# Start-up parameter loads split between the Activation and Sync queues, and the opening weight loads of each expert layer reordered around the crowded branch

A Trainium2 kernel in raw Bass, reviewed for correctness before it was run.

## The reference

~~~python
import math, functools
import jax, jax.numpy as jnp
from jax import lax
import numpy as np
D_MODEL = 1024
BATCH = 1
SEQ = 512
DEPTH = 2
DEC_BATCH = 1
DEC_SEQ = 32
PAST_LEN = 256
CHUNK = 64
Q_BLOCK = 128
HEAD_DIM = 64
ROPE_THETA = 10000.0
NORM_EPS = 1e-6
NEG_INF = -1e30
POOL_WINDOWS = (2, 4, 8, 16)
POOL_GROUPS = len(POOL_WINDOWS)
POOL_DIM = D_MODEL // 2
POOL_GROUP_DIM = POOL_DIM // POOL_GROUPS
POOL_HIST = max(POOL_WINDOWS) - 1
DSA_HEADS = (D_MODEL // 2) // HEAD_DIM
DSA_KV_HEADS = 2
DSA_TOPK = 256
IDX_HEADS = 4
IDX_DIM = 64
SB_HEADS = (D_MODEL // 2) // HEAD_DIM
DIFF_HEADS = (D_MODEL // 2) // (2 * HEAD_DIM)
MOE_GROUPS = 4
MOE_EXPERTS_PER_GROUP = 4
MOE_EXPERTS = MOE_GROUPS * MOE_EXPERTS_PER_GROUP
MOE_TOPK_INNER = 2
MOE_HIDDEN = D_MODEL // 2
N_EVEN = (DEPTH + 1) // 2
N_ODD = DEPTH // 2
EVEN_WIDTHS = (POOL_DIM, DSA_HEADS * HEAD_DIM, DSA_KV_HEADS * HEAD_DIM, DSA_KV_HEADS * HEAD_DIM,
               IDX_HEADS * IDX_DIM, IDX_DIM, IDX_HEADS)
EVEN_IN = sum(EVEN_WIDTHS)
EVEN_MIX = POOL_DIM + DSA_HEADS * HEAD_DIM
ODD_WIDTHS = (SB_HEADS * HEAD_DIM,) * 3 + (DIFF_HEADS * 2 * HEAD_DIM,) * 3
ODD_IN = sum(ODD_WIDTHS)
ODD_MIX = SB_HEADS * HEAD_DIM + DIFF_HEADS * 2 * HEAD_DIM
kernel_name = 'hybrid_stream_pool_dsa_stickbreak_diff_hmoe'
def _split_points(widths):
    return [int(v) for v in np.cumsum(widths)[:-1]]
def rmsnorm(x, g):
    xf = x.astype(jnp.float32)
    y = xf * lax.rsqrt(jnp.mean(xf * xf, axis=-1, keepdims=True) + NORM_EPS)
    return (y * g.astype(jnp.float32)).astype(x.dtype)
def rope(x, pos):
    half = x.shape[-1] // 2
    inv = ROPE_THETA ** (-jnp.arange(half, dtype=jnp.float32) / half)
    ang = pos.astype(jnp.float32)[:, None] * inv[None, :]
    shape = (1, pos.shape[0]) + (1,) * (x.ndim - 3) + (half,)
    cos, sin = jnp.cos(ang).reshape(shape), jnp.sin(ang).reshape(shape)
    xf = x.astype(jnp.float32)
    x1, x2 = xf[..., :half], xf[..., half:]
    return jnp.concatenate([x1 * cos - x2 * sin, x2 * cos + x1 * sin], axis=-1).astype(x.dtype)
def chunk_end(pos):
    return (pos // CHUNK + 1) * CHUNK
def sweep_queries(fn, q_args, q_pos):
    tq = q_pos.shape[0]
    if tq <= Q_BLOCK or tq % Q_BLOCK != 0:
        return fn(*q_args, q_pos)
    nb = tq // Q_BLOCK
    blocks = tuple(jnp.moveaxis(a.reshape((a.shape[0], nb, Q_BLOCK) + a.shape[2:]), 1, 0) for a in q_args)
    out = lax.map(lambda xs: fn(*xs), blocks + (q_pos.reshape(nb, Q_BLOCK),))
    out = jnp.moveaxis(out, 0, 1)
    return out.reshape((out.shape[0], tq) + out.shape[3:])
def pool_mix(u_ext, pos, w_pool, pool_scale):
    t = pos.shape[0]
    cs = jnp.cumsum(u_ext.astype(jnp.float32), axis=1)
    cs = jnp.pad(cs, ((0, 0), (1, 0), (0, 0)))
    u_new = u_ext[:, POOL_HIST:].astype(jnp.float32)
    outs = []
    for g, win in enumerate(POOL_WINDOWS):
        c0, c1 = g * POOL_GROUP_DIM, (g + 1) * POOL_GROUP_DIM
        hi = cs[:, POOL_HIST + 1:, c0:c1]
        lo = cs[:, POOL_HIST + 1 - win:POOL_HIST + 1 - win + t, c0:c1]
        cnt = jnp.minimum(pos + 1, win).astype(jnp.float32)[None, :, None]
        d = ((hi - lo) / cnt - u_new[..., c0:c1]).astype(u_ext.dtype)
        outs.append(d @ w_pool[g])
    return jnp.concatenate(outs, axis=-1) * pool_scale
def dsa_attend(q, qi, wi, q_pos, *, k, v, ki, k_pos, n_sel):
    b, tq, h, dh = q.shape
    g = k.shape[2]
    s_idx = jax.nn.relu(jnp.einsum('bthd,bsd->bths', qi, ki).astype(jnp.float32))
    s_idx = jnp.einsum('bths,bth->bts', s_idx, wi.astype(jnp.float32))
    lim = chunk_end(q_pos)
    adm = k_pos[None, :] < lim[:, None]
    s_idx = jnp.where(adm[None], s_idx, NEG_INF)
    _, sel = lax.top_k(s_idx, n_sel)
    valid = k_pos[sel] < lim[None, :, None]
    ks = jax.vmap(lambda kb, ib: kb[ib])(k, sel)
    vs = jax.vmap(lambda vb, ib: vb[ib])(v, sel)
    qg = q.reshape(b, tq, g, h // g, dh)
    sc = jnp.einsum('btgrd,btkgd->btgrk', qg, ks).astype(jnp.float32) * dh ** -0.5
    sc = jnp.where(valid[:, :, None, None, :], sc, NEG_INF)
    p = jax.nn.softmax(sc, axis=-1)
    o = jnp.einsum('btgrk,btkgd->btgrd', p.astype(vs.dtype), vs)
    return o.reshape(b, tq, h * dh)
def sb_attend(q, q_pos, *, k, v, k_pos):
    b, tq, h, dh = q.shape
    z = jnp.einsum('bthd,bshd->bhts', q, k).astype(jnp.float32) * dh ** -0.5
    causal = (k_pos[None, :] < q_pos[:, None])[None, None]
    lb = jnp.where(causal, jax.nn.log_sigmoid(-z), 0.0)
    suffix = lax.cumsum(lb, axis=3, reverse=True) - lb
    a = jnp.where(causal, jnp.exp(jax.nn.log_sigmoid(z) + suffix), 0.0)
    o = jnp.einsum('bhts,bshd->bthd', a.astype(v.dtype), v)
    return o.reshape(b, tq, h * dh)
def diff_attend(q, q_pos, *, k, v, k_pos, lam, gain, out_scale):
    b, tq, h, _, dh = q.shape
    sc = jnp.einsum('bthcd,bshcd->bhcts', q, k).astype(jnp.float32) * dh ** -0.5
    mask = k_pos[None, :] < chunk_end(q_pos)[:, None]
    p = jax.nn.softmax(jnp.where(mask, sc, NEG_INF), axis=-1)
    a = p[:, :, 0] - lam * p[:, :, 1]
    o = jnp.einsum('bhts,bshe->bthe', a.astype(v.dtype), v).astype(jnp.float32)
    o = o * lax.rsqrt(jnp.mean(o * o, axis=-1, keepdims=True) + NORM_EPS) * gain.astype(jnp.float32) * out_scale
    return o.astype(v.dtype).reshape(b, tq, h * 2 * dh)
def even_mixer(hn, pos, pool_hist, k_hist, v_hist, ki_hist, w_in, w_pool, pool_scale, w_out):
    b, t, _ = hn.shape
    u, q, k, v, qi, ki, wi = jnp.split(hn @ w_in, _split_points(EVEN_WIDTHS), axis=-1)
    q = rope(q.reshape(b, t, DSA_HEADS, HEAD_DIM), pos)
    k = rope(k.reshape(b, t, DSA_KV_HEADS, HEAD_DIM), pos)
    v = v.reshape(b, t, DSA_KV_HEADS, HEAD_DIM)
    qi = rope(qi.reshape(b, t, IDX_HEADS, IDX_DIM), pos)
    ki = rope(ki, pos)
    wi = wi * (IDX_HEADS * IDX_DIM) ** -0.5
    u_ext = jnp.concatenate([pool_hist, u], axis=1)
    a_out = pool_mix(u_ext, pos, w_pool, pool_scale)
    k_all = jnp.concatenate([k_hist, k], axis=1)
    v_all = jnp.concatenate([v_hist, v], axis=1)
    ki_all = jnp.concatenate([ki_hist, ki], axis=1)
    n_keys = k_all.shape[1]
    attend = functools.partial(dsa_attend, k=k_all, v=v_all, ki=ki_all,
                               k_pos=jnp.arange(n_keys, dtype=jnp.int32), n_sel=min(DSA_TOPK, n_keys // 4))
    b_out = sweep_queries(attend, (q, qi, wi), pos)
    y = jnp.concatenate([a_out, b_out], axis=-1) @ w_out
    return y, u_ext[:, -POOL_HIST:], k, v, ki
def odd_mixer(hn, pos, sbk_hist, sbv_hist, dk_hist, dv_hist, w_in, diff_lambda, diff_subln, w_out, lam_init):
    b, t, _ = hn.shape
    sq, sk, sv, dq, dk, dv = jnp.split(hn @ w_in, _split_points(ODD_WIDTHS), axis=-1)
    sq = sq.reshape(b, t, SB_HEADS, HEAD_DIM)
    sk = sk.reshape(b, t, SB_HEADS, HEAD_DIM)
    sv = sv.reshape(b, t, SB_HEADS, HEAD_DIM)
    dq = rope(dq.reshape(b, t, DIFF_HEADS, 2, HEAD_DIM), pos)
    dk = rope(dk.reshape(b, t, DIFF_HEADS, 2, HEAD_DIM), pos)
    dv = dv.reshape(b, t, DIFF_HEADS, 2 * HEAD_DIM)
    sk_all = jnp.concatenate([sbk_hist, sk], axis=1)
    sv_all = jnp.concatenate([sbv_hist, sv], axis=1)
    dk_all = jnp.concatenate([dk_hist, dk], axis=1)
    dv_all = jnp.concatenate([dv_hist, dv], axis=1)
    k_pos = jnp.arange(sk_all.shape[1], dtype=jnp.int32)
    lp = diff_lambda.astype(jnp.float32)
    lam = jnp.exp(jnp.sum(lp[0] * lp[1])) - jnp.exp(jnp.sum(lp[2] * lp[3])) + lam_init
    c_out = sweep_queries(functools.partial(sb_attend, k=sk_all, v=sv_all, k_pos=k_pos), (sq,), pos)
    d_out = sweep_queries(functools.partial(diff_attend, k=dk_all, v=dv_all, k_pos=k_pos, lam=lam,
                                            gain=diff_subln, out_scale=1.0 - lam_init), (dq,), pos)
    y = jnp.concatenate([c_out, d_out], axis=-1) @ w_out
    return y, sk, sv, dk, dv
def hier_moe(x, w_group, b_group, w_expert, b_expert, w1, w3, w2):
    n = x.shape[0]
    g_logits = (x @ w_group).astype(jnp.float32) + b_group.astype(jnp.float32)
    g_sel = jnp.argmax(g_logits, axis=-1)
    g_hot = jax.nn.one_hot(g_sel, MOE_GROUPS, dtype=jnp.float32)
    g_gate = jnp.sum(jax.nn.softmax(g_logits, axis=-1) * g_hot, axis=-1, keepdims=True)
    e_logits = jnp.einsum('nd,gde->nge', x, w_expert).astype(jnp.float32) + b_expert.astype(jnp.float32)
    e_logits = jnp.sum(e_logits * g_hot[:, :, None], axis=1)
    top_v, top_i = lax.top_k(e_logits, MOE_TOPK_INNER)
    top_w = jax.nn.softmax(top_v, axis=-1) * g_gate
    inner = jnp.sum(jax.nn.one_hot(top_i, MOE_EXPERTS_PER_GROUP, dtype=jnp.float32) * top_w[..., None], axis=1)
    gate = (g_hot[:, :, None] * inner[:, None, :]).reshape(n, MOE_EXPERTS).astype(x.dtype)
    y = jnp.zeros_like(x)
    for e in range(MOE_EXPERTS):
        hid = jax.nn.silu(x @ w1[e]) * (x @ w3[e])
        y = y + gate[:, e:e + 1] * (hid @ w2[e])
    return y
def setup_inputs(seed: int = 0) -> dict:
    key = jax.random.key(seed)
    ks = iter(jax.random.split(key, 40))
    def nrm(shape, scale=1.0):
        return jax.random.normal(next(ks), shape, jnp.float32) * scale
    def gain(shape):
        return 1.0 + nrm(shape, 0.1)
    return {
        'x_prompt': nrm((BATCH, SEQ, D_MODEL)),
        'x_sample': nrm((DEC_BATCH, DEC_SEQ, D_MODEL)),
        'cache_pool': nrm((N_EVEN, DEC_BATCH, POOL_HIST, POOL_DIM)),
        'cache_dsa_k': nrm((N_EVEN, DEC_BATCH, PAST_LEN, DSA_KV_HEADS, HEAD_DIM)),
        'cache_dsa_v': nrm((N_EVEN, DEC_BATCH, PAST_LEN, DSA_KV_HEADS, HEAD_DIM)),
        'cache_idx_k': nrm((N_EVEN, DEC_BATCH, PAST_LEN, IDX_DIM)),
        'cache_sb_k': nrm((N_ODD, DEC_BATCH, PAST_LEN, SB_HEADS, HEAD_DIM)),
        'cache_sb_v': nrm((N_ODD, DEC_BATCH, PAST_LEN, SB_HEADS, HEAD_DIM)),
        'cache_diff_k': nrm((N_ODD, DEC_BATCH, PAST_LEN, DIFF_HEADS, 2, HEAD_DIM)),
        'cache_diff_v': nrm((N_ODD, DEC_BATCH, PAST_LEN, DIFF_HEADS, 2 * HEAD_DIM)),
        'norm_mix': gain((DEPTH, D_MODEL)),
        'norm_ffn': gain((DEPTH, D_MODEL)),
        'norm_final': gain((D_MODEL,)),
        'w_in_even': nrm((N_EVEN, D_MODEL, EVEN_IN), D_MODEL ** -0.5),
        'w_pool': nrm((N_EVEN, POOL_GROUPS, POOL_GROUP_DIM, POOL_GROUP_DIM), POOL_GROUP_DIM ** -0.5),
        'pool_scale': gain((N_EVEN, POOL_DIM)),
        'w_out_even': nrm((N_EVEN, EVEN_MIX, D_MODEL), EVEN_MIX ** -0.5),
        'w_in_odd': nrm((N_ODD, D_MODEL, ODD_IN), D_MODEL ** -0.5),
        'diff_lambda': nrm((N_ODD, 4, HEAD_DIM), 0.1),
        'diff_subln': gain((N_ODD, 2 * HEAD_DIM)),
        'w_out_odd': nrm((N_ODD, ODD_MIX, D_MODEL), ODD_MIX ** -0.5),
        'moe_w_group': nrm((DEPTH, D_MODEL, MOE_GROUPS), D_MODEL ** -0.5),
        'moe_b_group': nrm((DEPTH, MOE_GROUPS), 0.01),
        'moe_w_expert': nrm((DEPTH, MOE_GROUPS, D_MODEL, MOE_EXPERTS_PER_GROUP), D_MODEL ** -0.5),
        'moe_b_expert': nrm((DEPTH, MOE_GROUPS, MOE_EXPERTS_PER_GROUP), 0.01),
        'moe_w1': nrm((DEPTH, MOE_EXPERTS, D_MODEL, MOE_HIDDEN), D_MODEL ** -0.5),
        'moe_w3': nrm((DEPTH, MOE_EXPERTS, D_MODEL, MOE_HIDDEN), D_MODEL ** -0.5),
        'moe_w2': nrm((DEPTH, MOE_EXPERTS, MOE_HIDDEN, D_MODEL), MOE_HIDDEN ** -0.5),
    }
def reference(x_prompt, x_sample, cache_pool, cache_dsa_k, cache_dsa_v, cache_idx_k, cache_sb_k, cache_sb_v,
              cache_diff_k, cache_diff_v, norm_mix, norm_ffn, norm_final, w_in_even, w_pool, pool_scale,
              w_out_even, w_in_odd, diff_lambda, diff_subln, w_out_odd, moe_w_group, moe_b_group,
              moe_w_expert, moe_b_expert, moe_w1, moe_w3, moe_w2):
    b, t, d = x_prompt.shape
    bd, td, _ = x_sample.shape
    past = cache_dsa_k.shape[2]
    dt = x_prompt.dtype
    pos_p = jnp.arange(t, dtype=jnp.int32)
    pos_s = past + jnp.arange(td, dtype=jnp.int32)
    h_p, h_s = x_prompt, x_sample
    pool_p, dsak_p, dsav_p, idxk_p, sbk_p, sbv_p, dfk_p, dfv_p = [], [], [], [], [], [], [], []
    pool_s, dsak_s, dsav_s, idxk_s, sbk_s, sbv_s, dfk_s, dfv_s = [], [], [], [], [], [], [], []
    for l in range(DEPTH):
        i = l // 2
        if l % 2 == 0:
            ew = (w_in_even[i], w_pool[i], pool_scale[i], w_out_even[i])
            y, pt, k, v, ki = even_mixer(
                rmsnorm(h_p, norm_mix[l]), pos_p, jnp.zeros((b, POOL_HIST, POOL_DIM), dt),
                jnp.zeros((b, 0, DSA_KV_HEADS, HEAD_DIM), dt), jnp.zeros((b, 0, DSA_KV_HEADS, HEAD_DIM), dt),
                jnp.zeros((b, 0, IDX_DIM), dt), *ew)
            h_p = h_p + y
            pool_p.append(pt); dsak_p.append(k); dsav_p.append(v); idxk_p.append(ki)
            y, pt, k, v, ki = even_mixer(rmsnorm(h_s, norm_mix[l]), pos_s, cache_pool[i], cache_dsa_k[i],
                                         cache_dsa_v[i], cache_idx_k[i], *ew)
            h_s = h_s + y
            pool_s.append(pt); dsak_s.append(k); dsav_s.append(v); idxk_s.append(ki)
        else:
            lam_init = 0.8 - 0.6 * math.exp(-0.3 * l)
            ow = (w_in_odd[i], diff_lambda[i], diff_subln[i], w_out_odd[i], lam_init)
            y, sk, sv, dk, dv = odd_mixer(
                rmsnorm(h_p, norm_mix[l]), pos_p,
                jnp.zeros((b, 0, SB_HEADS, HEAD_DIM), dt), jnp.zeros((b, 0, SB_HEADS, HEAD_DIM), dt),
                jnp.zeros((b, 0, DIFF_HEADS, 2, HEAD_DIM), dt), jnp.zeros((b, 0, DIFF_HEADS, 2 * HEAD_DIM), dt), *ow)
            h_p = h_p + y
            sbk_p.append(sk); sbv_p.append(sv); dfk_p.append(dk); dfv_p.append(dv)
            y, sk, sv, dk, dv = odd_mixer(rmsnorm(h_s, norm_mix[l]), pos_s, cache_sb_k[i], cache_sb_v[i],
                                          cache_diff_k[i], cache_diff_v[i], *ow)
            h_s = h_s + y
            sbk_s.append(sk); sbv_s.append(sv); dfk_s.append(dk); dfv_s.append(dv)
        mw = (moe_w_group[l], moe_b_group[l], moe_w_expert[l], moe_b_expert[l], moe_w1[l], moe_w3[l], moe_w2[l])
        h_p = h_p + hier_moe(rmsnorm(h_p, norm_ffn[l]).reshape(b * t, d), *mw).reshape(b, t, d)
        h_s = h_s + hier_moe(rmsnorm(h_s, norm_ffn[l]).reshape(bd * td, d), *mw).reshape(bd, td, d)
    y_prompt = rmsnorm(h_p, norm_final)
    y_sample = rmsnorm(h_s, norm_final)
    return (y_prompt, y_sample,
            jnp.stack(pool_p), jnp.stack(dsak_p), jnp.stack(dsav_p), jnp.stack(idxk_p),
            jnp.stack(sbk_p), jnp.stack(sbv_p), jnp.stack(dfk_p), jnp.stack(dfv_p),
            jnp.stack(pool_s), jnp.stack(dsak_s), jnp.stack(dsav_s), jnp.stack(idxk_s),
            jnp.stack(sbk_s), jnp.stack(sbv_s), jnp.stack(dfk_s), jnp.stack(dfv_s))
_drawn_inputs = setup_inputs
def setup_inputs(seed=0):
    import zlib
    import numpy as np
    out = dict(_drawn_inputs(seed))
    spreads = {}
    factors = {'moe_b_expert': 3.501}
    for name, (base, spread) in spreads.items():
        noise = np.random.default_rng([zlib.crc32(name.encode()), seed]).standard_normal(out[name].shape)
        drawn = base * np.exp(spread * noise) if base else spread * noise
        out[name] = __import__('jax').numpy.asarray(drawn.astype(out[name].dtype))
    for name, factor in factors.items():
        out[name] = (out[name] * factor).astype(out[name].dtype)
    return out
~~~

## The kernel before

This version passed the check below.

Parts that the change does not touch are left out, as marked.

~~~python
import concourse.bass as bass
from concourse import mybir
from contextlib import ExitStack
F32 = mybir.dt.float32
U32 = mybir.dt.uint32
I32 = mybir.dt.int32
ALU = mybir.AluOpType
ACT = mybir.ActivationFunctionType
AX_X = mybir.AxisListType.X
P = 128
DM = 1024
KC = DM // P
SEQ, DEC, PAST = 512, 32, 256
NT = 5
ROWS = [P] * 4 + [DEC]
NTOK = SEQ + DEC
NKEY = SEQ + PAST + DEC
HD = 64
CHUNK = 64
HIST = 15
WINDOWS = (2, 4, 8, 16)
UEXT = HIST + SEQ + HIST + DEC
USAM = HIST + SEQ + HIST
PROMPT_SEL, SAMPLE_SEL = 128, 72
KIW = 68
NE = 16
FH = 512
CAP = 96
EPS = 1e-6
NEG = -1e30
TAKEN = -3e38
LAM_INIT = 0.8 - 0.6 * 0.7408182206817179
C_COS, C_SIN, C_ID, C_CHUNK, C_CAUSAL, C_RCNT, C_IOTA, C_TOKEN, C_EPS = 0, 160, 320, 448, 960, 1472, 1536, 1632, 1637
C_N = 1638
S_U, S_Q, S_KV = 0, 1, 2
SB_K, SB_V, SB_Q = 1, 2, 0
DF_K, DF_V, DF_Q = 4, 1, 2
OUT_EVEN, OUT_ODD = (0, 4), (0, 4)
W1, W3, W2 = (1, 3), (2, 5), (0, 4)
def tok(t):
    return slice(P * t, P * t + ROWS[t])
# ... lines 42 to 47 left out
HEADS = {"dsa": 8, "sb": 8, "diff": 4}
LN_EXP_SET = 6
LAG = 2
ITEMS = {"dsa": ("kv", "ki", "q", "kT", "qiT", "qT", "ix0", "ix1", "ix2", "ix3"),
# ... lines 52 to 191 left out
def stream_kernel(nc, x_prompt, x_sample, cache_pool, cache_dsa_k, cache_dsa_v, cache_idx_k, cache_sb_k,
                  cache_sb_v, cache_diff_k, cache_diff_v, norm_mix, norm_ffn, norm_final, w_in_even, w_pool,
                  pool_scale, w_out_even, w_in_odd, diff_lambda, diff_subln, w_out_odd, moe_w_group,
                  moe_b_group, moe_w_expert, moe_b_expert, moe_w1, moe_w3, moe_w2, constants,
                  y_prompt, y_sample, pool_p, dsak_p, dsav_p, idxk_p, sbk_p, sbv_p, dfk_p, dfv_p,
                  pool_s, dsak_s, dsav_s, idxk_s, sbk_s, sbv_s, dfk_s, dfv_s):
    steps = schedule()
    plan = bank_plan(steps)
    NB = 6
    number = {key: i for i, (key, _) in enumerate(plan)}
    reader = dict(plan)
    rank, last_rank = {}, {"act": 0, "dve": 0}
# ... lines 204 to 207 left out
    with ctx:
        def sb(name, shape, dt=F32):
            return ctx.enter_context(nc.sbuf_tensor(name, shape, dt))
        def sem(name):
            return ctx.enter_context(nc.semaphore(name))
        h = sb("h", [P, NT, DM])
        normed = sb("normed", [P, NT * DM])
        xT = sb("xT", [P, KC, NTOK])
        slot = sb("slot", [P, 6, 4096])
        const = sb("const", [P, C_N])
        params = sb("params", [P, 664])
# ... lines 219 to 224 left out
        ident = const[:, C_ID:C_ID + P]
        g_norm = params[:, 0:32].rearrange("p (n k) -> p n k", n=4)
        w_router = params[:, 32:352].rearrange("p (l k n) -> p l k n", l=2, k=KC)
        b_router = params[:, 352:392].rearrange("p (l n) -> p l n", l=2)
        scale_pool = params[:, 392:396]
        gain_diff = params[:, 396:397]
        gain_out = params[:, 397:398]
        lam_in = params[:, 400:656]
        lam_dot = params[:, 656:658]
        lam_exp = params[:, 658:660]
# ... lines 235 to 266 left out
        ropeB = area(512)
        lo, hi = slot[:, 3, :], slot[:, 5, :]
        crow = lo[:, 0:1024].rearrange("p (b n) -> p b n", b=2)
        score = lo[:, 1024:2048].rearrange("p (r n) -> p r n", r=2)
# ... lines 271 to 294 left out
        gsilu = arena[:, 4608:4992]
        ghid = arena[:, 5120:5888].rearrange("p (r m n) -> p r m n", r=2, m=4)
        yrow = arena[:, 5888:7936].rearrange("p (r d) -> p r d", r=2)
        first_y = normed[:, :].rearrange("p (t d) -> p t d", t=NT)
        second_y = arena[:, 0:5120].rearrange("p (t d) -> p t d", t=NT)
        upto = arena[:, 8000:8128]
        ones = arena[:, 8128:8256]
        chosen = arena[:, 8256:8416].rearrange("p (c n) -> p c n", c=2)
        mask = arena[:, 8416:8496]
        place = arena[:, 8496:8576]
        spot = arena[:, 8576:8656]
        picked = arena[:, 8656:8816].rearrange("p (c n) -> p c n", c=2)
        at_place = arena[:, 8816:9776].rearrange("p (c n) -> p c n", c=2 * NT)
        token_at = arena[:, 9776:9936].rearrange("p (c n) -> p c n", c=2 * NT)
        place_c = arena[:, 9936:9946]
        spot_c = arena[:, 9946:9956]
        most = arena[:, 9956:9957]
        tokens_of = arena[:, 9960:9976].bitcast(U32)
        y_rows = arena[:, 9976:9986].bitcast(U32)
        most_int = arena[:, 9988:9989].bitcast(I32)
        xn_of = [(slot[:, 1, 0:3 * DM] if n in (1, 3) else lo[:, 1024:4096]).rearrange("p (r d) -> p r d", r=3)
                 for n in range(5)]
        junk_of = [slot[:, 1, 3 * DM:4 * DM] if n in (1, 3) else hi[:, 0:DM] for n in range(5)]
        fin = normed[:, :].rearrange("p (t d) -> p t d", t=NT)
        gfin = slot[:, 0, 0:DM]
        lam_tmp = crow[:, 1, 0:HD]
        histrow = ropeA
        poolout = ropeB
        bank = ctx.enter_context(nc.psum_tensor("bank", [P, 8, 512], F32))
        x_dram = [nc.dram_tensor(f"normed_rows{l}", [NTOK, DM], F32, kind="Internal").ap() for l in range(2)]
        y_dram = [nc.dram_tensor(f"expert_rows{l}", [NE * CAP, DM], F32, kind="Internal").ap()
                  for l in range(2)]
        x_in = [sem(f"x_in{t}") for t in range(NT)]
        const_in = sem("const_in")
        gains_in = sem("gains_in")
        small_in = sem("small_in")
        slot_in = [sem(f"slot{s}_in") for s in range(6)]
        kiw_in = sem("kiw_in")
        wpool_in = sem("wpool_in")
        hist_in = sem("hist_in")
        krow_in = sem("krow_in")
        vrow_in = sem("vrow_in")
        w13_in = [[sem(f"{q}_w13_in{l}") for q in ("even", "odd")] for l in range(2)]
        w2_in = [[sem(f"{q}_w2_in{l}") for q in ("even", "odd")] for l in range(2)]
        gfin_in = sem("gfin_in")
        bank_filled = sem("bank_filled")
        bank_read = {"act": sem("bank_read_act"), "dve": sem("bank_read_dve")}
        out_filled = sem("out_filled")
        out_read = sem("out_read")
        squared = sem("squared")
        root_ready = sem("root_ready")
        xn_ready = sem("xn_ready")
        zeros_set = sem("zeros_set")
        rope_out = sem("rope_out")
        index_ready = sem("index_ready")
        abs_ready = sem("abs_ready")
        soft_ready = sem("soft_ready")
        tail_ready = sem("tail_ready")
        expo_in = sem("expo_in")
        exp_done = sem("exp_done")
        prob_ready = sem("prob_ready")
        osq_ready = sem("osq_ready")
        ors_ready = sem("ors_ready")
        sums_ready = sem("sums_ready")
        pooled_ready = sem("pooled_ready")
        lam_dots = sem("lam_dots")
        lam_exps = sem("lam_exps")
        out_rows = sem("out_rows")
        out_vals = sem("out_vals")
# ... lines 364 to 374 left out
        xg_in = [[sem(f"xg_in{l}{r}") for r in range(3)] for l in range(2)]
        xg_turned = [sem(f"xg_turned{l}") for l in range(2)]
        xgT_ready = [sem(f"xgT_ready{l}") for l in range(2)]
        up_done = [sem(f"up_done{l}") for l in range(2)]
# ... lines 379 to 403 left out
        MECHS = ("dsa", "sb", "diff")
        tiles_before = {m: NT * i for i, m in enumerate(MECHS)}
        heads_before = {"dsa": 0, "sb": 8 * NT, "diff": 16 * NT}
        maps_before = heads_before
        def head_no(mech, t, hd):
            return heads_before[mech] + t * HEADS[mech] + hd
        def map_no(mech, t, hd, c):
            n = 2 if mech == "diff" else 1
            return maps_before[mech] + (t * HEADS[mech] + hd) * n + c
        heads = [(m, "pT", t, hd) for m in MECHS for t in range(NT) for hd in range(HEADS[m])]
        def xn(n, t):
            return xn_of[n][:, t % 3, :]
        def rope_no(mech, t, part):
            return (0 if mech == "dsa" else 2 * NT) + 2 * t + part
        def rows2d(ap):
            return ap.rearrange("a b s g d -> (a b s) (g d)")
        @block.sync
        def _(sp):
            sp.dma_start(h[:, 0, :], x_prompt[0, 0:P]).then_inc(x_in[0], 16)
            sp.dma_start(const[:, :], constants).then_inc(const_in, 16)
            for t in range(1, 4):
                sp.dma_start(h[:, t, :], x_prompt[0, P * t:P * t + P]).then_inc(x_in[t], 16)
            sp.dma_start(h[0:DEC, 4, :], x_sample[0]).then_inc(x_in[4], 16)
            w_even = w_in_even[0].rearrange("(p k) n -> p k n", k=KC)
            for s, c in ((S_U, 0), (S_KV, 1024), (S_Q, 512)):
                sp.dma_start(slot[:, s, :].rearrange("p (k n) -> p k n", k=KC), w_even[:, :, c:c + 512])\
                  .then_inc(slot_in[s], 16)
                if s == S_U:
                    sp.dma_start(histrow[0:HIST, :], cache_pool[0, 0]).then_inc(hist_in, 16)
                    sp.dma_start(kiw, w_even[:, :, 1536:1536 + KIW]).then_inc(kiw_in, 16)
            sp.dma_start(wpool, w_pool[0].rearrange("g c n -> c g n")).then_inc(wpool_in, 16)
            ck = crow[:, :, 0:256].rearrange("p b (g u d) -> p b g u d", g=2, u=2)
            for b in range(2):
                for u in range(2):
                    sp.dma_start(ck[:, b, :, u, :], cache_dsa_k[0, 0, P * b:P * b + P]).then_inc(krow_in, 16)
                    sp.dma_start(crow[:, b, 256 + HD * u:256 + HD * u + HD],
                                 cache_idx_k[0, 0, P * b:P * b + P]).then_inc(krow_in, 16)
                sp.dma_start(vdsa[:, 4 + b, :], cache_dsa_v[0, 0, P * b:P * b + P]
                             .rearrange("p g d -> p (g d)")).then_inc(vrow_in, 16)
            def w_out_load(w, slots, waits):
                for j in range(2):
                    waits[j]()
                    sp.dma_start(slot[:, slots[j], :].rearrange("p (k n) -> p k n", k=4),
                                 w[0].rearrange("(k p) n -> p k n", p=P)[:, 4 * j:4 * j + 4, :])\
                      .then_inc(slot_in[slots[j]], 16)
            w_out_load(w_out_even, OUT_EVEN, (lambda: sp.wait_ge(bank_filled, number[("us",)] + 1),
                                              lambda: None))
            def w13_load(l, e, par, first=None):
                for w, s in ((moe_w3, W3), (moe_w1, W1)):
                    if first:
                        first(s[par])
                    sp.dma_start(slot[:, s[par], :].rearrange("p (k n) -> p k n", k=KC),
                                 w[l, e].rearrange("(p k) n -> p k n", k=KC)).then_inc(w13_in[l][par], 16)
            def w2_load(l, e, par, first=None):
                if first:
                    first(W2[par])
                sp.dma_start(slot[:, W2[par], :].rearrange("p (k n) -> p k n", k=4),
                             moe_w2[l, e].rearrange("(k p) n -> p k n", p=P)).then_inc(w2_in[l][par], 16)
            def experts(l, first, then=()):
                for par in range(2):
                    w13_load(l, par, par, first)
                    w2_load(l, par, par, first)
                full = crowded(sp, l)
                with sp.If(full):
                    with sp.Fori(0, NE // 2 - 1) as i:
                        for par in range(2):
                            sp.wait_ge(moe_y[l], (2 * i + par + 1) * NT)
                            w13_load(l, 2 * i + 2 + par, par)
                            w2_load(l, 2 * i + 2 + par, par)
                    sp.wait_ge(moe_y[l], NE * NT)
                    for load in then:
                        load()
                with sp.Else():
                    with sp.Fori(0, NE // 2 - 1) as i:
                        for par in range(2):
                            sp.wait_ge(up_done[l], 2 * i + par + 1)
                            w13_load(l, 2 * i + 2 + par, par)
                            sp.wait_ge(down_done[l], 2 * i + par + 1)
                            w2_load(l, 2 * i + 2 + par, par)
                    sp.wait_ge(up_done[l], NE - 1)
                    for load in then[0:2]:
                        load()
                    sp.wait_ge(down_done[l], NE - 1)
                    for load in then[2:]:
                        load()
                    sp.wait_ge(down_done[l], NE)
            def mixer_left(layer, mech, freed):
                def wait(s):
                    key = freed.get(s)
                    sp.wait_ge(bank_filled, number[key] + 1)
                    if s == 1:
                        n = 2 * layer + 1
                        sp.wait_ge(bank_filled, number[("xT", n, NT - 1, 1)] + 1)
                        all_x_stored(sp, layer)
                    if s in (3, 5):
                        sp.wait_ge(out_read, tiles_before[mech] + NT)
                        taken(sp, (mech, "oT", NT - 1))
                return wait
            def odd_load(s, c, then):
                if then:
                    sp.wait_ge(bank_filled, number[then] + 1)
                sp.dma_start(slot[:, s, :].rearrange("p (k n) -> p k n", k=KC),
                             w_in_odd[0].rearrange("(p k) n -> p k n", k=KC)[:, :, 512 * c:512 * c + 512])\
                  .then_inc(slot_in[s], 16)
            left = ("y", 0, NT - 1, 1)
            experts(0, mixer_left(0, "dsa", {1: ("dsa", "q", 4), 2: ("dsa", "kv", 4), 0: left, 4: left,
                                             3: left, 5: left}),
                    (lambda: odd_load(SB_K, 1, None), lambda: odd_load(SB_V, 2, None),
# ... lines 512 to 532 left out
            experts(1, mixer_left(1, "diff", {1: ("diff", "v", 4), 2: ("diff", "q", 4), 0: left, 4: left,
                                              3: left, 5: left}))
            sp.dma_start(gfin, norm_final.partition_broadcast(P)).then_inc(gfin_in, 16)
            for t in range(NT):
                sp.wait_ge(fin_ready, t + 1)
# ... lines 538 to 544 left out
        def _(pe):
# ... lines 546 to 553 left out
            def weights(s, n=KC):
                return slot[:, s, :].rearrange("p (k n) -> p k n", k=n)
            def step_T(n, t):
                pe.wait_ge(xn_ready, NT * n + t + 1)
# ... lines 558 to 573 left out
            def transposes(key, srcs, r):
                b = fill(key)
                for i, s in enumerate(srcs):
                    last = nc.tensor.transpose(b[0:s.shape[1], P * i:P * i + r], s, ident[0:r, 0:r])
                last.then_inc(bank_filled, 1)
# ... lines 579 to 643 left out
            def step_A(mech, g):
# ... lines 645 to 665 left out
                if 0 <= g - LAG < NT * count:
# ... lines 667 to 669 left out
                    pe.wait_ge(prob_ready, n + 1)
                    for i, (_, kr) in enumerate(key_blocks(t)):
                        last = nc.tensor.transpose(b[0:kr, P * i:P * i + r],
                                                   prob[0:r, n % 2, P * i:P * i + kr], ident[0:r, 0:r])
                    last.then_inc(bank_filled, 1)
                if 0 <= g - LAG - 1 < NT * count:
# ... lines 676 to 691 left out
                    out = bank[:, NB + tile % 2, :]
                    for i, (vb, kr) in enumerate(blocks):
                        last = nc.tensor.matmul(out[0:r, w * hd:w * hd + w], probT[0:kr, n % 2, i, 0:r],
                                                vals[0:kr, vb, c:c + w], start=(i == 0),
# ... lines 696 to 736 left out
            def step_R(l, t):
                b = fill(("router", l, t))
                xT_ready(2 * l + 1, t)
                for k in range(KC):
                    last = nc.tensor.matmul(b[0:ROWS[t], 0:20], xT[:, k, tok(t)], w_router[:, l, k, :],
                                            start=(k == 0), stop=(k == KC - 1))
                last.then_inc(bank_filled, 1)
# ... lines 744 to 764 left out
            def experts(l):
# ... lines 766 to 769 left out
                full = crowded(pe, l)
                with pe.If(full):
                    all_tokens(l)
                with pe.Else():
                    own_tokens(l)
            def turn_rows(l, e, r3, par):
# ... lines 776 to 778 left out
                for k in range(KC):
                    last = nc.tensor.transpose(bank[:, k // 4, CAP * (k % 4):CAP * (k % 4) + CAP],
                                               xg[0:CAP, r3, :].rearrange("r (p k) -> r k p", k=KC)[:, k, :],
                                               ident[0:CAP, 0:CAP])
                last.then_inc(xg_turned[l], 1)
            def up(l, e, par):
                pe.wait_ge(w13_in[l][par], 32 * (e // 2) + 32)
                pe.wait_ge(xgT_ready[l], e + 1)
                if e >= 2:
                    pe.wait_ge(ghid_done[l], e - 1)
                for w, b in ((W1, 2 + 2 * par), (W3, 3 + 2 * par)):
                    for m in range(4):
                        for k in range(KC):
# ... lines 792 to 815 left out
            def all_tokens(l):
                with pe.Fori(0, NE // 2) as i:
                    for par in range(2):
                        expert_body(l, 2 * i + par, i, par)
            def expert_body(l, n, pairs, par):
                pe.wait_ge(w13_in[l][par], 32 * pairs + 32)
                pe.wait_ge(y_added[l], NT * n + 1)
                for m in range(4):
                    if m >= 2:
                        pe.wait_ge(silu_done[l], 4 * n + (m - 1))
                        pe.wait_ge(hid_done[l], 4 * n + (m - 1))
                    for w, first, done in ((W1, 4 * (m % 2), moe_g[l]), (W3, 4 * (m % 2) + 2, moe_u[l])):
                        for k in range(KC):
                            for s in range(2):
                                last = nc.tensor.matmul(bank[:, first + s, 0:NTOK // 2],
                                                        weights(w[par])[:, k, P * m:P * m + P],
                                                        xT[:, k, NTOK // 2 * s:NTOK // 2 * (s + 1)],
# ... lines 833 to 868 left out
        def _(act):
# ... lines 870 to 1010 left out
            def step_U(g):
                for key, lo_, hi_ in ((("dsa", "a", g), 0, SEQ), (("dsa", "as", g), SEQ, NTOK)):
                    b = filled(act, key)
                    read(nc.scalar.activation(mixT[:, g, lo_:hi_], b[:, 0:hi_ - lo_], ACT.Copy,
                                              scale=scale_pool[:, g:g + 1]))
            def router(l):
                act.wait_ge(route_in, l + 1)
                nc.scalar.activation(r_exp, r_arg, ACT.Exp).then_inc(route_exp, 1)
            def all_tokens(l):
                with act.Fori(0, NE // 2) as i:
                    for par in range(2):
                        n = 2 * i + par
# ... lines 1023 to 1037 left out
                if e >= 2:
                    act.wait_ge(y_stored[l][e % 2], 16 * (e // 2))
                nc.scalar.copy(yrow[0:CAP, e % 2, :].rearrange("p (j n) -> p j n", j=2), bank[0:CAP, 6:8, :])\
                  .then_inc(yrow_ready[l], 1)
                act.wait_ge(yrow_ready[l], e + 1)
                act.dma_start(y_dram[l][CAP * e:CAP * e + CAP, :], yrow[0:CAP, e % 2, :])\
                   .then_inc(y_stored[l][e % 2], 16)
            def experts(l):
                full = crowded(act, l)
                with act.If(full):
                    all_tokens(l)
                with act.Else():
                    for e in range(NE):
                        own_silu(l, e)
                        if e > 0:
                            own_rows(l, e - 1)
                    own_rows(l, NE - 1)
            def step_u():
                for f in range(4):
                    b = filled(act, ("u", f))
                    read(nc.scalar.copy(uT[:, f, HIST:HIST + SEQ], b))
                b = filled(act, ("us",))
                read(nc.scalar.copy(uT[:, :, USAM:UEXT], b[:, 0:4 * DEC].rearrange("p (f n) -> p f n", f=4)))
                b = filled(act, ("hist",))
                read(nc.scalar.copy(uT[:, :, HIST + SEQ:USAM],
                                    b[:, 0:64].rearrange("p (f n) -> p f n", f=4)[:, :, 0:HIST]))
                for key, dst, row in ((("pool_p",), pool_p, poolout), (("pool_s",), pool_s, histrow)):
                    b = filled(act, key)
                    read(nc.scalar.copy(row[0:HIST, :], b[0:HIST, :]))
                    taken(act, key)
                    act.dma_start(dst[0, 0], row[0:HIST, :]).then_inc(out_pool, 16)
            def step_lambda():
                act.wait_ge(lam_dots, 1)
                nc.scalar.activation(lam_exp, lam_dot, ACT.Exp).then_inc(lam_exps, 1)
            for n, g in enumerate((norm_mix[0], norm_ffn[0], norm_mix[1], norm_ffn[1])):
                act.dma_start(g_norm[:, n, :], g.rearrange("(p k) -> p k", k=KC)).then_inc(gains_in, 16)
            with nc.allow_non_contiguous_dma(reason="a few columns of parameters"):
                act.dma_start(scale_pool, pool_scale[0].rearrange("(g p) -> p g", p=P)).then_inc(small_in, 16)
                act.dma_start(gain_diff, diff_subln[0].rearrange("(p a) -> p a", a=1)).then_inc(small_in, 16)
                for l in range(2):
                    act.dma_start(w_router[:, l, :, 0:4], moe_w_group[l].rearrange("(p k) n -> p k n", k=KC))\
                       .then_inc(small_in, 16)
                    for g in range(4):
                        act.dma_start(w_router[:, l, :, 4 + 4 * g:8 + 4 * g],
                                      moe_w_expert[l, g].rearrange("(p k) n -> p k n", k=KC))\
                           .then_inc(small_in, 16)
            for l in range(2):
                act.dma_start(b_router[:, l, 0:4], moe_b_group[l].partition_broadcast(P)).then_inc(small_in, 16)
                act.dma_start(b_router[:, l, 4:20], moe_b_expert[l].rearrange("g n -> (g n)")
                              .partition_broadcast(P)).then_inc(small_in, 16)
            act.dma_start(lam_in, diff_lambda[0].rearrange("a n -> (a n)").partition_broadcast(P))\
               .then_inc(small_in, 16)
            act.wait_ge(const_in, 16)
            for kind, *a in steps:
                if kind == "N":
                    step_N(*a)
                elif kind == "u":
                    step_u()
                elif kind == "P":
                    step_P(*a)
                elif kind == "A":
                    step_A(*a)
                elif kind == "F":
                    step_F(*a)
                elif kind == "O":
                    step_O(*a)
                elif kind == "Ub":
                    if a[0] == 0:
                        act.wait_ge(small_in, 16 * SMALL_LOADS)
                    step_U(*a)
                elif kind == "router":
                    router(*a)
                elif kind == "experts":
                    experts(*a)
                    log_and_exp_table()
                elif kind == "lambda":
                    step_lambda()
        @block.vector
        def _(dve):
            chain = [0]
            tt = nc.vector.tensor_tensor
            def link(ins):
                chain[0] += 1
                ins.then_inc(dve_step, 1)
                dve.wait_ge(dve_step, chain[0])
            def read(ins, key):
# ... lines 1124 to 1150 left out
            def step_T(n, t):
                r = ROWS[t]
                for j in range(2):
                    key = ("xT", n, t, j)
                    b = filled(dve, key)[:, :].rearrange("p (k n) -> p k n", k=4)[:, :, 0:r]
                    g = g_norm[:, n, 4 * j:4 * j + 4].unsqueeze(2).broadcast_to([P, 4, r])
                    read(tt(xT[:, 4 * j:4 * j + 4, tok(t)], b, g, ALU.mult), key)
            def rope_products(bank_ap, t, c, n, at_):
# ... lines 1159 to 1339 left out
            def step_R(l, t):
                key = ("router", l, t)
                r = ROWS[t]
                read(tt(logits[0:r, t, :], filled(dve, key)[0:r, 0:20], b_router[0:r, l, :], ALU.add), key)
            def router(l):
                dve.wait_ge(out_rows, 16 * (2 * NT if l == 0 else 4 * NT))
# ... lines 1346 to 1426 left out
            def all_tokens(l):
                with dve.Fori(0, NE // 2) as i:
                    for par in range(2):
                        n = 2 * i + par
# ... lines 1431 to 1445 left out
            def own_turned(l, e):
                dve.wait_ge(xg_turned[l], e + 1)
                if e >= 2:
                    dve.wait_ge(up_done[l], e - 1)
                g = g_norm[:, 2 * l + 1, :].rearrange("p (b k) -> p b k", b=2).unsqueeze(3)\
                    .broadcast_to([P, 2, 4, CAP])
                tt(xgT[:, e % 2].rearrange("p (b k) n -> p b k n", b=2),
# ... lines 1453 to 1459 left out
                   bank[:, 3 + 2 * (e % 2), 0:4 * CAP], ALU.mult).then_inc(ghid_done[l], 1)
            def own_tokens(l):
                own_turned(l, 0)
                for e in range(NE):
                    if e + 1 < NE:
                        own_turned(l, e + 1)
                    own_hid(l, e)
            def step_C(l, t):
                r = ROWS[t]
                dve.wait_ge(picked_in[l][t], 32)
                for c, y in ((0, first_y), (1, second_y)):
                    w = (route[:, 250:255], route[:, 255:260])[c]
                    nc.vector.scalar_tensor_tensor(out=h[0:r, t, :], in0=y[0:r, t, :], scalar=w[0:r, t:t + 1],
                                                   in1=h[0:r, t, :], op0=ALU.mult, op1=ALU.add)\
                      .then_inc(h_added, 1)
                    dve.wait_ge(h_added, 2 * NT * l + 2 * t + c + 1)
            def experts(l):
                full = crowded(dve, l)
                with dve.If(full):
                    all_tokens(l)
                with dve.Else():
                    own_tokens(l)
            def step_lambda():
                dots = lam_in.rearrange("p (a n) -> p a n", a=4)
                for i in range(2):
                    link(nc.vector.tensor_tensor_reduce(lam_tmp, dots[:, 2 * i, :], dots[:, 2 * i + 1, :], 1.0,
                                                        0.0, ALU.mult, ALU.add, lam_dot[:, i:i + 1]))
                nc.vector.tensor_scalar(gain_out, gain_diff, 1.0 - LAM_INIT, None, ALU.mult)\
                  .then_inc(lam_dots, 1)
                dve.wait_ge(lam_exps, 1)
                link(tt(lam, lam_exp[:, 0:1], lam_exp[:, 1:2], ALU.subtract))
                nc.vector.tensor_scalar(lam, lam, LAM_INIT, None, ALU.add).then_inc(lam_exps, 1)
                dve.wait_ge(lam_exps, 2)
            dve.wait_ge(const_in, 16)
            dve.wait_ge(gains_in, 64)
            for kind, *a in steps:
                if kind == "X":
                    step_X(*a)
                elif kind == "T":
                    step_T(*a)
                elif kind == "P":
                    step_P(*a)
                elif kind == "A":
                    step_A(*a)
                elif kind == "F":
                    step_F(*a)
                elif kind == "Ub":
                    step_U(*a)
                elif kind == "y":
                    step_y(*a)
                elif kind == "C":
                    step_C(*a)
                elif kind == "R":
                    if a == [0, 0]:
                        dve.wait_ge(small_in, 16 * SMALL_LOADS)
                    step_R(*a)
                elif kind == "router":
                    router(*a)
                elif kind == "experts":
                    experts(*a)
                elif kind == "lambda":
                    step_lambda()
        @block.gpsimd
        def _(pool):
            chain = [0]
            def link(ins):
                chain[0] += 1
                ins.then_inc(pool_step, 1)
                pool.wait_ge(pool_step, chain[0])
# ... lines 1529 to 1602 left out
            def sums(g):
# ... lines 1604 to 1609 left out
                for i in range(g + 1):
                    dst = (sumA, sumB)[(g - i + g) % 2] if False else (sumA, sumB)[(g + (g - i)) % 2]
                    first = 2 * width - 1
                    if g >= 1:
                        pool.wait_ge(pooled_ready, g)
                    ins = gtt(dst[:, first:UEXT], src[:, first:UEXT], src[:, first - width:UEXT - width], ALU.add)
                    if i == g:
                        ins.then_inc(sums_ready, 1)
# ... lines 1618 to 1620 left out
            def own_tokens(l):
                all_x_stored(pool, l)
                for e in range(NE):
                    if e >= 3:
                        pool.wait_ge(xg_turned[l], e - 2)
                    pool.indirect_dma_start(
                        out=xg[0:CAP, e % 3, :], out_offset=None, in_=x_dram[l],
                        in_offset=bass.IndirectOffsetOnAxis(tokens_of[0:CAP, e:e + 1], 0))\
                        .then_inc(xg_in[l][e % 3], 16)
                for r in range(2):
                    pool.wait_ge(y_stored[l][r], 16 * (NE // 2))
                for t in range(NT):
                    for c, y in ((0, first_y), (1, second_y)):
                        pool.indirect_dma_start(
                            out=y[0:ROWS[t], t, :], out_offset=None, in_=y_dram[l],
                            in_offset=bass.IndirectOffsetOnAxis(y_rows[0:ROWS[t], NT * c + t:NT * c + t + 1], 0))\
                            .then_inc(picked_in[l][t], 16)
            def experts(l):
                full = crowded(pool, l)
                with pool.If(full):
                    pool.wait_ge(y_added[l], NE * NT + 1)
                    for t in range(NT):
                        for y in (first_y, second_y):
                            pool.memset(y[:, t, :], 0.0).then_inc(picked_in[l][t], 16)
                with pool.Else():
                    own_tokens(l)
            for kind, *a in steps:
                if kind == "P":
                    step_P(*a)
                elif kind == "A":
                    step_A(*a)
                elif kind == "X":
                    step_X(*a)
                elif kind == "Us":
                    sums(*a)
                elif kind == "experts":
                    experts(*a)
SMALL_LOADS = 2 + 2 * 5 + 2 * 2 + 1
_INS = ['x_prompt', 'x_sample', 'cache_pool', 'cache_dsa_k', 'cache_dsa_v', 'cache_idx_k', 'cache_sb_k',
        'cache_sb_v', 'cache_diff_k', 'cache_diff_v', 'norm_mix', 'norm_ffn', 'norm_final', 'w_in_even',
        'w_pool', 'pool_scale', 'w_out_even', 'w_in_odd', 'diff_lambda', 'diff_subln', 'w_out_odd',
        'moe_w_group', 'moe_b_group', 'moe_w_expert', 'moe_b_expert', 'moe_w1', 'moe_w3', 'moe_w2']
_OUTS = [(1, 512, 1024), (1, 32, 1024),
         (1, 1, 15, 512), (1, 1, 512, 2, 64), (1, 1, 512, 2, 64), (1, 1, 512, 64),
         (1, 1, 512, 8, 64), (1, 1, 512, 8, 64), (1, 1, 512, 4, 2, 64), (1, 1, 512, 4, 128),
         (1, 1, 15, 512), (1, 1, 32, 2, 64), (1, 1, 32, 2, 64), (1, 1, 32, 64),
         (1, 1, 32, 8, 64), (1, 1, 32, 8, 64), (1, 1, 32, 4, 2, 64), (1, 1, 32, 4, 128)]
def _constants():
    import numpy as np
    c = np.zeros((P, C_N), np.float32)
    half = HD // 2
    inv = (np.float32(10000.0) ** (-np.arange(half, dtype=np.float32) / np.float32(half))).astype(np.float32)
    p = np.arange(P)
    for t in range(NT):
        pos = (P * t if t < 4 else PAST) + p
        ang = pos.astype(np.float32)[:, None] * inv[None, :]
        c[:, C_COS + 32 * t:C_COS + 32 * t + 32] = np.cos(ang)
        c[:, C_SIN + 32 * t:C_SIN + 32 * t + 32] = np.sin(ang)
    c[:, C_ID:C_ID + P] = np.eye(P)
    k = np.arange(P)
    c[:, C_CHUNK + 384:C_CHUNK + 512] = np.where(k[None, :] < (p[:, None] // CHUNK + 1) * CHUNK, 0.0, NEG)
    c[:, C_CAUSAL + 384:C_CAUSAL + 512] = np.where(k[None, :] < p[:, None], 0.0, NEG)
    for g, w in enumerate(WINDOWS):
        c[:, C_RCNT + 16 * g:C_RCNT + 16 * g + 16] = 1.0 / np.minimum(np.arange(16) + 1, w)
    c[:, C_IOTA:C_IOTA + CAP] = np.arange(CAP)
    c[:, C_EPS] = EPS
    c[:, C_TOKEN:C_TOKEN + NT] = P * np.arange(NT)[None, :] + p[:, None]
    return c
def kernel(**inputs):
    import numpy as _np
    import concourse.bacc as _bacc
    from concourse import mybir as _mybir
# ... lines 1693 to 1698 left out
    for name, a in arrays.items():
        args.append(nc.dram_tensor(name, a.shape, _mybir.dt.from_np(a.dtype), kind="ExternalInput").ap())
    for i, shape in enumerate(_OUTS):
        args.append(nc.dram_tensor(f"out_{i}", shape, _mybir.dt.float32, kind="ExternalOutput").ap())
# ... lines 1703 to 1706 left out
~~~

## The change

The Activation engine should begin computing sooner, so its queue now issues only the gain of the first norm, under `gain_in`. The other three gains, the router weights and biases, the pool scale and the lambda vectors move to the Sync queue under `small_in`, whose total becomes 20 loads. In each expert layer, expert 1's `moe_w1` and `moe_w2` blocks are loaded after the crowded test. On the gathered path they also wait for the first turned rows, so that bulk weight traffic does not delay expert 0's token gather.

~~~diff
--- before.py
+++ after.py
@@ -325,9 +325,9 @@
         y_dram = [nc.dram_tensor(f"expert_rows{l}", [NE * CAP, DM], F32, kind="Internal").ap()
                   for l in range(2)]
         x_in = [sem(f"x_in{t}") for t in range(NT)]
         const_in = sem("const_in")
-        gains_in = sem("gains_in")
+        gain_in = sem("gain_in")
         small_in = sem("small_in")
         slot_in = [sem(f"slot{s}_in") for s in range(6)]
         kiw_in = sem("kiw_in")
         wpool_in = sem("wpool_in")
@@ -439,33 +439,57 @@
                     sp.dma_start(crow[:, b, 256 + HD * u:256 + HD * u + HD],
                                  cache_idx_k[0, 0, P * b:P * b + P]).then_inc(krow_in, 16)
                 sp.dma_start(vdsa[:, 4 + b, :], cache_dsa_v[0, 0, P * b:P * b + P]
                              .rearrange("p g d -> p (g d)")).then_inc(vrow_in, 16)
+            for n, g in ((1, norm_ffn[0]), (2, norm_mix[1]), (3, norm_ffn[1])):
+                sp.dma_start(g_norm[:, n, :], g.rearrange("(p k) -> p k", k=KC)).then_inc(small_in, 16)
+            with nc.allow_non_contiguous_dma(reason="a few columns of parameters"):
+                sp.dma_start(scale_pool, pool_scale[0].rearrange("(g p) -> p g", p=P)).then_inc(small_in, 16)
+                sp.dma_start(gain_diff, diff_subln[0].rearrange("(p a) -> p a", a=1)).then_inc(small_in, 16)
+                for l in range(2):
+                    sp.dma_start(w_router[:, l, :, 0:4], moe_w_group[l].rearrange("(p k) n -> p k n", k=KC))\
+                      .then_inc(small_in, 16)
+                    for g in range(4):
+                        sp.dma_start(w_router[:, l, :, 4 + 4 * g:8 + 4 * g],
+                                      moe_w_expert[l, g].rearrange("(p k) n -> p k n", k=KC))\
+                          .then_inc(small_in, 16)
+            for l in range(2):
+                sp.dma_start(b_router[:, l, 0:4], moe_b_group[l].partition_broadcast(P)).then_inc(small_in, 16)
+                sp.dma_start(b_router[:, l, 4:20], moe_b_expert[l].rearrange("g n -> (g n)")
+                              .partition_broadcast(P)).then_inc(small_in, 16)
+            sp.dma_start(lam_in, diff_lambda[0].rearrange("a n -> (a n)").partition_broadcast(P))\
+               .then_inc(small_in, 16)
             def w_out_load(w, slots, waits):
                 for j in range(2):
                     waits[j]()
                     sp.dma_start(slot[:, slots[j], :].rearrange("p (k n) -> p k n", k=4),
                                  w[0].rearrange("(k p) n -> p k n", p=P)[:, 4 * j:4 * j + 4, :])\
                       .then_inc(slot_in[slots[j]], 16)
             w_out_load(w_out_even, OUT_EVEN, (lambda: sp.wait_ge(bank_filled, number[("us",)] + 1),
                                               lambda: None))
+            def w_load(w, s, l, e, par):
+                sp.dma_start(slot[:, s, :].rearrange("p (k n) -> p k n", k=KC),
+                             w[l, e].rearrange("(p k) n -> p k n", k=KC)).then_inc(w13_in[l][par], 16)
             def w13_load(l, e, par, first=None):
                 for w, s in ((moe_w3, W3), (moe_w1, W1)):
                     if first:
                         first(s[par])
-                    sp.dma_start(slot[:, s[par], :].rearrange("p (k n) -> p k n", k=KC),
-                                 w[l, e].rearrange("(p k) n -> p k n", k=KC)).then_inc(w13_in[l][par], 16)
+                    w_load(w, s[par], l, e, par)
             def w2_load(l, e, par, first=None):
                 if first:
                     first(W2[par])
                 sp.dma_start(slot[:, W2[par], :].rearrange("p (k n) -> p k n", k=4),
                              moe_w2[l, e].rearrange("(k p) n -> p k n", p=P)).then_inc(w2_in[l][par], 16)
             def experts(l, first, then=()):
-                for par in range(2):
-                    w13_load(l, par, par, first)
-                    w2_load(l, par, par, first)
+                w13_load(l, 0, 0, first)
+                w2_load(l, 0, 0, first)
+                first(W3[1])
+                w_load(moe_w3, W3[1], l, 1, 1)
                 full = crowded(sp, l)
                 with sp.If(full):
+                    first(W1[1])
+                    w_load(moe_w1, W1[1], l, 1, 1)
+                    w2_load(l, 1, 1, first)
                     with sp.Fori(0, NE // 2 - 1) as i:
                         for par in range(2):
                             sp.wait_ge(moe_y[l], (2 * i + par + 1) * NT)
                             w13_load(l, 2 * i + 2 + par, par)
@@ -473,8 +497,12 @@
                     sp.wait_ge(moe_y[l], NE * NT)
                     for load in then:
                         load()
                 with sp.Else():
+                    first(W1[1])
+                    sp.wait_ge(xg_turned[l], 1)
+                    w_load(moe_w1, W1[1], l, 1, 1)
+                    w2_load(l, 1, 1, first)
                     with sp.Fori(0, NE // 2 - 1) as i:
                         for par in range(2):
                             sp.wait_ge(up_done[l], 2 * i + par + 1)
                             w13_load(l, 2 * i + 2 + par, par)
@@ -1068,26 +1096,9 @@
                     act.dma_start(dst[0, 0], row[0:HIST, :]).then_inc(out_pool, 16)
             def step_lambda():
                 act.wait_ge(lam_dots, 1)
                 nc.scalar.activation(lam_exp, lam_dot, ACT.Exp).then_inc(lam_exps, 1)
-            for n, g in enumerate((norm_mix[0], norm_ffn[0], norm_mix[1], norm_ffn[1])):
-                act.dma_start(g_norm[:, n, :], g.rearrange("(p k) -> p k", k=KC)).then_inc(gains_in, 16)
-            with nc.allow_non_contiguous_dma(reason="a few columns of parameters"):
-                act.dma_start(scale_pool, pool_scale[0].rearrange("(g p) -> p g", p=P)).then_inc(small_in, 16)
-                act.dma_start(gain_diff, diff_subln[0].rearrange("(p a) -> p a", a=1)).then_inc(small_in, 16)
-                for l in range(2):
-                    act.dma_start(w_router[:, l, :, 0:4], moe_w_group[l].rearrange("(p k) n -> p k n", k=KC))\
-                       .then_inc(small_in, 16)
-                    for g in range(4):
-                        act.dma_start(w_router[:, l, :, 4 + 4 * g:8 + 4 * g],
-                                      moe_w_expert[l, g].rearrange("(p k) n -> p k n", k=KC))\
-                           .then_inc(small_in, 16)
-            for l in range(2):
-                act.dma_start(b_router[:, l, 0:4], moe_b_group[l].partition_broadcast(P)).then_inc(small_in, 16)
-                act.dma_start(b_router[:, l, 4:20], moe_b_expert[l].rearrange("g n -> (g n)")
-                              .partition_broadcast(P)).then_inc(small_in, 16)
-            act.dma_start(lam_in, diff_lambda[0].rearrange("a n -> (a n)").partition_broadcast(P))\
-               .then_inc(small_in, 16)
+            act.dma_start(g_norm[:, 0, :], norm_mix[0].rearrange("(p k) -> p k", k=KC)).then_inc(gain_in, 16)
             act.wait_ge(const_in, 16)
             for kind, *a in steps:
                 if kind == "N":
                     step_N(*a)
@@ -1490,9 +1501,9 @@
                 link(tt(lam, lam_exp[:, 0:1], lam_exp[:, 1:2], ALU.subtract))
                 nc.vector.tensor_scalar(lam, lam, LAM_INIT, None, ALU.add).then_inc(lam_exps, 1)
                 dve.wait_ge(lam_exps, 2)
             dve.wait_ge(const_in, 16)
-            dve.wait_ge(gains_in, 64)
+            dve.wait_ge(gain_in, 16)
             for kind, *a in steps:
                 if kind == "X":
                     step_X(*a)
                 elif kind == "T":
@@ -1654,9 +1665,9 @@
                 elif kind == "Us":
                     sums(*a)
                 elif kind == "experts":
                     experts(*a)
-SMALL_LOADS = 2 + 2 * 5 + 2 * 2 + 1
+SMALL_LOADS = 3 + 2 + 2 * 5 + 2 * 2 + 1
 _INS = ['x_prompt', 'x_sample', 'cache_pool', 'cache_dsa_k', 'cache_dsa_v', 'cache_idx_k', 'cache_sb_k',
         'cache_sb_v', 'cache_diff_k', 'cache_diff_v', 'norm_mix', 'norm_ffn', 'norm_final', 'w_in_even',
         'w_pool', 'pool_scale', 'w_out_even', 'w_in_odd', 'diff_lambda', 'diff_subln', 'w_out_odd',
         'moe_w_group', 'moe_b_group', 'moe_w_expert', 'moe_b_expert', 'moe_w1', 'moe_w3', 'moe_w2']
~~~

## The check

The check is the build for the chip, then a run in the instruction-level simulator with its race detector on. The run must end, and the outputs must be finite and agree with the reference within bounds. The ways it can end:

A. it passes
B. a data race: two accesses to the same memory (SBUF, PSUM or DRAM) that nothing orders, a PSUM bank conflict among them
C. a semaphore race: a wait that different increments can meet, or an increment or clear that is not ordered with a wait and can change what the wait sees
D. deadlock or hang: instructions wait on each other for ever, whether the build finds the cycle, the simulator stops, or the run times out
E. NaN or inf turns up in an output or on the way
F. wrong values: finite, but they differ from the reference by more than the check allows
G. a read of memory that was never written or still holds another tile's data, or an access out of bounds
H. the build refuses the kernel: no space, an operand or instruction that the hardware rules do not allow, or a check of the builder such as low-precision accumulation
I. the chip stops the program with an error

## The review, before the run

**`small_in` count.** Sync issues 3 gains, 2 columns (`scale_pool`, `gain_diff`), 2·(1+4) router weights, 2·2 biases and 1 `lam_in`, which is 20 loads. `SMALL_LOADS = 3 + 2 + 2 * 5 + 2 * 2 + 1` is also 20. The waits ask for 320, the full total, so no partial set of increments can meet them. All 20 are issued before Sync's first blocking wait, the one on `("us",)` in `w_out_load`. Activation's wait at `Ub` 0 therefore cannot close a cycle.

**`gain_in`.** There is one load, 16 increments and a wait of 16. It covers `g_norm[:, 0, :]`, the only gain that `step_T(0, t)` reads. Sync's later writes touch columns 8 to 31 of `params`, which are disjoint from columns 0 to 7. No visible line still uses `gains_in`.

**`g_norm[:, 1, :]`, the place deserving the least trust.** Vector used to wait for all four gains at the start. Its direct wait on `small_in` now comes only at `R` (0, 0), after `step_T(1, 0)` has multiplied by `g_norm[:, 1, ...]`. An indirect chain has to carry the ordering:
- Activation waits `small_in` ≥ 320 before `step_U(0)` writes `mixT`.
- The output projection on TensorE needs that `mixT`, and `h` needs the projection.
- Activation's own norm step for n = 1 follows `Ub` in its in-order program. If it came first, it would wait for an `h` that cannot exist yet.
- The normalised rows lead to `xn_ready`, the TensorE transposes, `bank_filled`, and then Vector's `filled(dve, key)`.

The DMA completion therefore happens before Vector's read. In the code shown, TensorE's read of `w_router` in `step_R` rests on the same kind of chain, and that version passed. Gains 2 and 3 are first read after Vector's direct wait. `b_router` and the lambda operands also come after it.

**Weight slots.** The order of slot claims is unchanged at 2, 1, 0, 5, 3, 4. Each still calls `first(...)` before its load, including the `out_read` and `taken` waits for slots 3 and 5. The loads of slots 3 and 4 only move later, so no earlier reader can be newly overtaken. Both branches contain the pair, so each path issues it exactly once.

**`w13_in[l][1]`.** `W3[1]` gives 16 and `W1[1]` gives 32, and `up` waits `32 * (e // 2) + 32`, which is 32 for e = 1. The next pair (48, 64) waits for `up_done` ≥ 2, which TensorE posts after passing its own wait. On the crowded path the gate is `moe_y` ≥ 2·NT. `w2_in[l][1]` still receives 16 per load.

**New wait `sp.wait_ge(xg_turned[l], 1)`.** The increment comes from `turn_rows` for expert 0. That needs Pool's gather, `tokens_of` from the router and the stored rows in `x_dram`. None of these needs slot 3 or 4. `up` for expert 0 needs only `w13_in[l][0]`, already issued, and `up` for expert 1 comes after the first turn. The semaphore has a single in-order incrementer, and Pool and Vector already wait on it. The crowded path never increments it, and Sync does not wait on it there.

**Crowded test moved earlier on Sync.** It depends on routing, not on expert 1's weights. The other engines already branch on it without regard to those loads, so there is no cycle.

**Loop and tail.** Trips 0 to 6 load experts 2 to 15 as before. The `then` loads keep their `up_done` and `down_done` gates.

**Shapes and build.** Every moved load keeps its access pattern, and the column loads stay under `allow_non_contiguous_dma`. Both queues are hardware DGE, and none of these loads casts. `w_load` reproduces the old expression. Numerics are untouched.

The remaining doubt is in the lines left out: a stray user of `gains_in`, or a missing link in the gain chain.

Chances: A 88%, B 4%, C 1%, D 3%, E 0.5%, F 1%, G 1%, H 1%, I 0.5%.

Forecast: A

## The result

The version passed the check.

## Why

The run ended with matching outputs and no race report. The waits that the change thinned out are therefore covered by others, at least on the path that ran.

**Totals.** Sync now adds to `small_in` 3 gains, 2 columns, 10 router loads, 4 bias loads and 1 lambda load. That is 20 loads, or 320 increments. `SMALL_LOADS = 3 + 2 + 2 * 5 + 2 * 2 + 1` is 20, so the waits on `16 * SMALL_LOADS` ask for all of them. Had the constant stayed at 17, a wait for 272 could have been met while some loads were still in flight, with nothing to say which. `gain_in` has one load and a wait for 16. The old 64 kept on it would have hung Vector.

**Gain 1.** This is the thinnest ordering. Vector reads `g_norm[:, n, 4 * j:4 * j + 4]` for n = 1 in `step_T`, before its own wait on `small_in` at `R` (0, 0). The order comes through Activation:
- Activation waits `16 * SMALL_LOADS` before `step_U(0)` writes `mixT`.
- The output projection consumes `mixT` and updates `h`, from which the n = 1 rows are normalised.
- `pe.wait_ge(xn_ready, NT * n + t + 1)` holds the transposes, and `filled(dve, key)` holds Vector.

The projection and Activation's norm step lie in lines left out. The clean race report supports this chain but does not display each link. Moving gain 0 into `small_in` as well, with Vector's opening wait dropped, would have let `step_T(0, 0)` read a gain that no wait shown orders before it.

**Sync's new burden.** All 20 loads stand in code order before `sp.wait_ge(bank_filled, number[("us",)] + 1)`, the first blocking wait on Sync shown. Activation's wait at `Ub` 0 thus depends on DMAs that Sync issues without waiting. Had the block been placed behind a wait for work that follows `Ub`, the two could have blocked each other.

**Weight slots.** The claims keep the order 2, 1, 0, 5, 3, 4, and each keeps its `first(...)`. The loads of slots 3 and 4 only move later. `w13_in[l][1]` gets 16 from `W3[1]` before the `If` and 16 from `W1[1]` in either branch, which meets the wait for 32 of `up` for e = 1 and of `expert_body` for n = 1. Omitting the pair from one branch would leave that path's TensorE waiting for ever.

**The wait on turned rows.** `sp.wait_ge(xg_turned[l], 1)` stands in Sync's `Else`, before the loads of slots 3 and 4. The increment shown is in `turn_rows`, fed by Pool's gather for expert 0. That needs routing results and `x_dram`, neither of which needs those two loads. `W3`, `W1` and `W2` of expert 0 are already issued. Placed before the `If`, the same wait would hold Sync on the crowded path, where no shown code increments `xg_turned`.

**Not settled.** Nothing shown says which branch the check's input takes in each layer, so one branch may be not run. No timing is shown, so whether the start or the gather became faster is not known either.

## On a chip

The pass does not show how the chip times twenty hardware-queue loads that share `small_in`. The Trainium skill's "DMA: Bandwidth & Descriptors" says a semaphore's intermediate value does not tell which bytes have landed, and here the waits shown ask for the full 320. Whether delaying the `moe_w1` and `moe_w2` loads helps the gather on a chip is not run.

## The review in hindsight

The forecast was right. The deciding step was to single out `g_norm[:, 1, :]`, whose direct wait had vanished from Vector. The review followed the order through Activation's `small_in` wait, `mixT`, `h`, `xn_ready` and `filled(dve, key)` instead of treating a missing wait as a race. Counting both sides of `small_in` and of `w13_in[l][1]`, and checking that expert 0's gather needs neither slot 3 nor slot 4, answered the other doubts that the printed lines can settle.

One sentence claimed more than the code shown gives: "`b_router` and the lambda operands also come after it." For `b_router` the wait at `R` (0, 0) shows this. The place of the `lambda` step in `schedule()` is in lines left out, and `step_lambda` on Vector has no visible wait on `small_in` of its own. The printed lines do not prove that place. A sounder argument was at hand: `lam_in` counted under `small_in` before the change too, the waits on the full total stand where they stood, and the earlier version passed, so whatever ordered the read of `lam_in` after its load there still does.

## What to carry to other kernels

When loads move from one semaphore to another, list every reader of each moved tensor and find the wait, direct or through other engines, that still orders it. Recount the loads against every constant that names their total, and let waits on a DMA semaphore shared by loads in flight together ask for the whole total of those loads. When a load moves behind a branch, check that each path issues it once and that a new wait sits only on paths that make its increment, from work that does not need the delayed load.
